# A change to a kernel

A Trainium2 kernel in raw Bass. Each change is traced through the code before it is run; then its result is given, and at the end why.

## The inputs

From the reference program:

~~~python
D_MODEL = 1024
BATCH = 1
SEQ = 2048
DEPTH = 1
CHUNK = 64
EPS = 1e-6
GDN_HEADS = 4
GDN_DK = 128
GDN_DV = 128
GDN_QK_W = GDN_HEADS * GDN_DK
GDN_V_W = GDN_HEADS * GDN_DV
CONV_WIDTH = 4
CONV_CH = 2 * GDN_QK_W + GDN_V_W
ATTN_Q_HEADS = 8
ATTN_KV_HEADS = 2
ATTN_GROUP = ATTN_Q_HEADS // ATTN_KV_HEADS
ATTN_HEAD_DIM = 64
ATTN_Q_W = ATTN_Q_HEADS * ATTN_HEAD_DIM
ATTN_KV_W = ATTN_KV_HEADS * ATTN_HEAD_DIM
WINDOW = 128
WINDOW_CHUNKS = WINDOW // CHUNK
MIX_W = GDN_V_W + ATTN_Q_W
D_FF = 4 * D_MODEL
IN_SIZES = [GDN_QK_W, GDN_QK_W, GDN_V_W, GDN_V_W, GDN_HEADS, GDN_HEADS, ATTN_Q_W, ATTN_KV_W, ATTN_KV_W]
IN_COLS = sum(IN_SIZES)
IN_SPLITS = [sum(IN_SIZES[:i + 1]) for i in range(len(IN_SIZES) - 1)]
kernel_name = 'hybrid_gdn_swa_streaming_block'
_drawn_inputs = setup_inputs
def setup_inputs(seed: int = 0) -> dict:
    key = jax.random.key(seed)
    ks = jax.random.split(key, 16)
    f32 = jnp.float32
    x = jax.random.normal(ks[0], (BATCH, SEQ, D_MODEL), f32)
    norm1_w = 1.0 + 0.02 * jax.random.normal(ks[1], (DEPTH, D_MODEL), f32)
    w_in = jax.random.normal(ks[2], (DEPTH, D_MODEL, IN_COLS), f32) * D_MODEL ** -0.5
    conv_w = jax.random.normal(ks[3], (DEPTH, CONV_WIDTH, CONV_CH), f32) * CONV_WIDTH ** -0.5
    a_log = jnp.log(jax.random.uniform(ks[4], (DEPTH, GDN_HEADS), f32, minval=1.0, maxval=16.0))
    dt = jnp.exp(jax.random.uniform(ks[5], (DEPTH, GDN_HEADS), f32,
                                    minval=float(np.log(1e-3)), maxval=float(np.log(1e-1))))
    dt_bias = dt + jnp.log(-jnp.expm1(-dt))
    gdn_norm_w = 1.0 + 0.02 * jax.random.normal(ks[6], (DEPTH, GDN_DV), f32)
    q_norm_w = 1.0 + 0.02 * jax.random.normal(ks[7], (DEPTH, ATTN_HEAD_DIM), f32)
    k_norm_w = 1.0 + 0.02 * jax.random.normal(ks[8], (DEPTH, ATTN_HEAD_DIM), f32)
    sinks = 0.5 * jax.random.normal(ks[9], (DEPTH, ATTN_Q_HEADS), f32)
    w_out = jax.random.normal(ks[10], (DEPTH, MIX_W, D_MODEL), f32) * MIX_W ** -0.5
    norm2_w = 1.0 + 0.02 * jax.random.normal(ks[11], (DEPTH, D_MODEL), f32)
    w1 = jax.random.normal(ks[12], (DEPTH, D_MODEL, D_FF), f32) * D_MODEL ** -0.5
    w2 = jax.random.normal(ks[13], (DEPTH, D_FF, D_MODEL), f32) * D_FF ** -0.5
    return {'x': x, 'norm1_w': norm1_w, 'w_in': w_in, 'conv_w': conv_w, 'a_log': a_log,
            'dt_bias': dt_bias, 'gdn_norm_w': gdn_norm_w, 'q_norm_w': q_norm_w,
            'k_norm_w': k_norm_w, 'sinks': sinks, 'w_out': w_out, 'norm2_w': norm2_w,
            'w1': w1, 'w2': w2}
def setup_inputs(seed=0):
    import zlib
    import numpy as np
    out = dict(_drawn_inputs(seed))
    spreads = {}
    factors = {'norm1_w': 3.592,
     'gdn_norm_w': 6.614,
     'q_norm_w': 8.0,
     'k_norm_w': 8.0,
     'sinks': 6.464,
     'norm2_w': 10.592}
    for name, (base, spread) in spreads.items():
        noise = np.random.default_rng([zlib.crc32(name.encode()), seed]).standard_normal(out[name].shape)
        drawn = base * np.exp(spread * noise) if base else spread * noise
        out[name] = __import__('jax').numpy.asarray(drawn.astype(out[name].dtype))
    for name, factor in factors.items():
        out[name] = (out[name] * factor).astype(out[name].dtype)
    return out
~~~

## The kernel

This version passes the check below. Parts that the changes do not touch are left out, as marked.

~~~python
import math
from contextlib import ExitStack
import numpy as np
import concourse.bass as bass
from concourse import mybir
F32 = mybir.dt.float32
F32R = mybir.dt.float32r
ALU = mybir.AluOpType
ACT = mybir.ActivationFunctionType
AX = mybir.AxisListType
P = 128
D = 1024
# ... lines 13 to 15 left out
TILES = TOK // P
KT = D // P
HEADS = 4
PAIRS = 4
STEPS = 8
HD = 64
BLOCK = 16
QUADS = 4
EARLY = 3
LEVELS = 3
# ... lines 26 to 38 left out
K_ID, K_ONE, K_MEAN, K_MEANX, K_HALF, K_CAUS, K_LEV = 0, 1, 2, 3, 4, 5, 6
N_CONST = K_LEV + 1
class Signal:
    def __init__(self, sem, per_group, credit=0, step=1):
        self.sem, self.per_group, self.credit, self.step = sem, per_group, credit, step
    def after(self, g, n):
        return g * (self.per_group * self.step) + n * self.step + self.credit
def build(nc, x, w, par, con, bias, out):
    with ExitStack() as ctx:
        def sb(name, shape, dt=F32, scope=ctx):
            return scope.enter_context(nc.sbuf_tensor(name, shape, dt))
        def signal(name, per_group, credit=0, step=1):
            return Signal(ctx.enter_context(nc.semaphore(name)), per_group, credit, step)
# ... lines 52 to 55 left out
        with ExitStack() as s:
# ... lines 57 to 59 left out
            gb = sb("gb", [P, 17 * BLOCK], F32, s)
            yb = sb("yb", [P, 64], F32, s)
            tmp = sb("tmp", [P, 512], F32, s)
        with ExitStack() as s:
            dl = sb("dl", [P, TILES, 256], F32, s)
# ... lines 65 to 84 left out
        at_ = sb("at", [P, TILES, HEADS, P])
        qk = sb("qk", [P, TILES, HEADS, P])
        xi = sb("xi", [P, TILES, HEADS, P])
        ti = sb("ti", [P, TILES, HEADS, P])
# ... lines 89 to 91 left out
        cst = sb("cst", [P, N_CONST, P])
        kn = sb("kn", [P, HD + TOK])
        row = sb("row", [64, TOK])
        bia = sb("bia", [P, 2, 2, 2, 2 * P])
        avr = sb("avr", [P, HD + TOK])
# ... lines 97 to 121 left out
        tb = sb("tb", [P, 17 * BLOCK])
        row_copy = nc.dram_tensor("row_copy", (HEADS, TOK), F32, kind="Internal").ap()
        ps = ctx.enter_context(nc.psum_tensor("ps", [P, 8, 512], F32))
# ... lines 125 to 127 left out
        ROWT = NS
        def lev(t):
            return 4 + t
        def outb(t, k):
            return 4 + 2 * (t % 2) + k
        def heads(b):
            return ps[:, b, :].rearrange("p (h c) -> p h c", h=HEADS)
        I = cst[:, K_ID, :]
        R = slice(0, 2 * HEADS)
# ... lines 137 to 139 left out
        LB, GC, NB, BIAS, DGC, EGC, CB, CD, SS, LSS, VB, EGL = (slice(4 * i, 4 * i + 4) for i in range(12))
        MAX, NMAX, SUM, SEXP, RDEN, SNK = (slice(4 * i, 4 * i + 4) for i in range(6))
        def flat(m):
            return m.rearrange("p h c -> p (h c)")
        def chunk(e):
            return slice(HD * e, HD * e + HD)
        def first_half(m, l):
            return m.rearrange("p (n two b) -> p n two b", two=2, b=BLOCK << l)[:, :, 0, :]
        def v_new(t):
            return vn[:, t % 2]
        def resid(t):
            return dl[:, 2 * (t % 2):2 * (t % 2) + 2].rearrange("p a (b c) -> p (a b) c", b=2)
        def o_root(t):
            return ti[:, t % 2]
        def mix(t):
            return ti[:, 2 + t % 2]
        def by_block(m):
# ... lines 157 to 164 stand in the diff
        diag_in = flat(xi[:, 0])
        diag_ti, diag_xi = (pts[:, n].rearrange("p e k -> p (e k)") for n in range(2))
        diag_turned = ss[:, 0].rearrange("p e k -> p (e k)")
        def blocks(m, b):
            return m[:, 0:17 * BLOCK].rearrange("p (m x) -> p m x", x=34 * b)[:, :, 0:2 * b * BLOCK].rearrange(
                "p m (r c) -> p m r c", c=BLOCK)
# ... lines 171 to 190 left out
        tb_zeroed = ctx.enter_context(nc.semaphore("tb_zeroed"))
        blk_in = signal("blk_in", 1)
        blk_ext = signal("blk_ext", 4)
        packed = signal("packed", QUADS * TILES)
# ... lines 195 to 201 stand in the diff
                   (("sq_ready", KT), ("acc_ready", KT), ("mean_done", 1), ("rt_ln", 1), ("rt_ready", 1),
                    ("hh_ready", KT), ("h_ready", KT))} for i in (1, 2))
        ht_ready = signal("ht_ready", KT)
        early_hi = signal("early_hi", EARLY)
# ... lines 206 to 230 left out
        p_y = signal("p_y", TILES * LEVELS)
        p_u = signal("p_u", TILES * LEVELS)
        p_x = signal("p_x", TILES * (LEVELS - 1))
        y_ready = signal("y_ready", TILES * LEVELS)
        t_ready = signal("t_ready", TILES * (LEVELS - 1))
        x_ready = signal("x_ready", TILES * LEVELS)
# ... lines 237 to 249 left out
        def _(sp):
# ... lines 251 to 253 left out
            sp.dma_start(cst[:, K_MEANX], con[:, K_MEANX]).then_inc(mean_loaded, 16)
# ... lines 255 to 265 left out
        def _(pool):
            def load_next(g):
                for i in range(XPARTS):
                    part = slice(i * (KT // XPARTS), (i + 1) * (KT // XPARTS))
# ... lines 270 to 273 left out
            pool.nop(nofuse=True)
            for part in (slice(0, K_MEANX), slice(K_MEANX + 1, N_CONST)):
                pool.dma_start(cst[:, part], con[:, part]).then_inc(const_loaded, 16)
            pool.wait_ge(unit_done.sem, unit_done.after(0, 1))
            pool.dma_start(bia[:], bias.rearrange("p (v j e k) -> p v j e k", v=2, j=2, e=2)).then_inc(bias_loaded, 16)
            with pool.Fori(0, GROUPS) as g:
# ... lines 280 to 287 left out
                pool.nop(nofuse=True)
                pool.dma_start(row_copy, row[HEADS:2 * HEADS, :]).then_inc(row_saved.sem, 16)
                pool.wait_ge(row_saved.sem, row_saved.after(g, 1))
                pool.nop(nofuse=True)
# ... lines 292 to 300 left out
                    nc.gpsimd.tensor_tensor(k_tile, k_tile, eg[:, t % 2], ALU.mult).then_inc(B["ks_r"].sem, 1)
                pool.wait_ge(normed.sem, normed.after(g, NORMS + 1))
                pool.nop(nofuse=True)
                nc.gpsimd.memset(ti[:], 0.0).then_inc(zeroed.sem, 1)
# ... lines 305 to 318 stand in the diff
                pool.nop(nofuse=True)
                for part in (slice(0, 2), slice(6, KT)):
                    pool.dma_start(xs[:, part], x[g, :, part]).then_inc(x_edge.sem, 16)
                pool.wait_ge(B["o2"].sem, B["o2"].after(g, TILES))
                pool.nop(nofuse=True)
                pool.dma_start(xs[:, 2:6], x[g, :, 2:6]).then_inc(x_mid.sem, 16)
                pool.wait_ge(unit_done.sem, unit_done.after(g, U_MLP + 32 + 16))
                pool.nop(nofuse=True)
                load_next((g + 1) % GROUPS)
                for m in range(KT):
                    pool.wait_ge(res.sem, res.after(g, 2 * KT + m + 1))
                    pool.nop(nofuse=True)
                    pool.dma_start(out[g, :, m], xs[:, m]).then_inc(y_stored.sem, 16)
                pool.wait_ge(y_stored.sem, y_stored.after(g, KT))
                pool.nop(nofuse=True)
# ... lines 334 to 339 left out
        def _(act):
            def split_hi(g, u, n=0, k=KT):
# ... lines 342 to 345 left out
                act.copy(w_h[:, b, 0:k], stage[:, s, 0:k]).then_inc(w_hi.sem, 1)
# ... lines 347 to 350 left out
            def root(N, g):
                act.wait_ge(N["mean_done"].sem, N["mean_done"].after(g, 1))
                act.activation(rt[:], ps[:, OV, :], ACT.Ln, bias=eps[:, 0:1]).then_inc(N["rt_ln"].sem, 1)
# ... lines 354 to 359 left out
            def n1_high(g, k):
                act.wait_ge(ht_ready.sem, ht_ready.after(g, k + 1))
                act.copy(h_h[:, k], ht[:, k % 2]).then_inc(N1["hh_ready"].sem, 1)
# ... lines 363 to 375 left out
            act.copy(k_half[:], cst[:, K_HALF, :]).then_inc(half_ready, 1)
            with act.Fori(0, GROUPS) as g:
                split_hi(g, 0, 1)
                act.wait_ge(unit_done.sem, unit_done.after(g, U_BA + 1))
                act.activation(X, ps[R, A0, :], ACT.Identity, scale=prm[R, C_SGN:C_SGN + 1],
# ... lines 381 to 392 left out
                def conv_input(i, s, split=True):
# ... lines 394 to 396 left out
                    act.copy(raw[:, s % 2, 3:], ps[:, A0 + (s + 1) % 2, :]).then_inc(raw_ready.sem, 1)
                    act.copy(raw[:, s % 2, 0:3], tail[:, i * 4 + s, :]).then_inc(raw_ready.sem, 1)
                    act.wait_ge(raw_ready.sem, raw_ready.after(g, (i * 4 + s) * 3 + 2))
                    act.nop(nofuse=True)
                    act.copy(tail[:, i * 4 + s, :], ps[:, A0 + (s + 1) % 2, TOK - 3:]).then_inc(raw_ready.sem, 1)
# ... lines 402 to 414 left out
                def gate(m):
# ... lines 416 to 418 left out
                    act.activation(zz[:, m], ps[:, A0 + (U_Z + m) % 2, :], ACT.Silu).then_inc(z_ready.sem, 1)
# ... lines 420 to 422 left out
                def norm_hi(n):
# ... lines 424 to 426 left out
                    act.nop(nofuse=True)
                    act.activation(nq_h[:, n % 2], aq[:, n - 1] if n else akr[:], ACT.Square).then_inc(nsq_hi.sem, 1)
                def norm_root(n):
                    act.wait_ge(nsum_done.sem, nsum_done.after(g, n + 1))
                    act.activation(rr[:, n % 2], ps[:, NS, :], ACT.Ln, bias=eps[:, 0:1]).then_inc(nln_done.sem, 1)
# ... lines 432 to 435 left out
                def decay(t):
# ... lines 437 to 442 left out
                    act.copy(sm[:, t, EGL].unsqueeze(2), eg[:, a, :, P - 1:P]).then_inc(B["egl"].sem, 1)
# ... lines 444 to 462 left out
                    act.activation(q2[:, t], qkvz[:, 0:4, t * P:t * P + P], ACT.Square, scale=Q_SCALE).then_inc(B["q2_r"].sem, 1)
                def pack(t):
                    wt(B["at_r"], t)
# ... lines 466 to 472 stand in the diff
                    key_log(t)
                    query_square(t)
                    delta(t)
                    row_scales(t)
                act.wait_ge(unit_done.sem, unit_done.after(g, U_AV + 1))
                act.copy(avr[:, 0:HD], avr[:, TOK:]).then_inc(vt_ready.sem, 1)
                act.wait_ge(vt_ready.sem, vt_ready.after(g, 1))
                act.copy(avr[:, HD:], ps[:, A0 + 1, :]).then_inc(copied.sem, 1)
# ... lines 481 to 484 left out
                act.copy(akr[:], ps[:, A0, :]).then_inc(copied.sem, 1)
# ... lines 486 to 489 left out
                for j in range(PAIRS):
                    act.wait_ge(unit_done.sem, unit_done.after(g, U_AQ + j + 1))
                    act.copy(aq[:, j], ps[:, A0 + (U_AQ + j) % 2, :]).then_inc(copied.sem, 1)
# ... lines 493 to 499 left out
                    if j == 3:
                        act.wait_ge(vt_sum.sem, vt_sum.after(g, 1))
                        act.copy(vt[:].rearrange("p c t k -> p c (t k)"), ps[:, PT:PT + 2, :]).then_inc(vt_ready.sem, 1)
# ... lines 503 to 505 left out
                for m in range(GATE):
# ... lines 507 to 509 left out
                        pass_pad()
                    if m == 2:
                        act.wait_ge(blk_out.sem, blk_out.after(g, 1))
                        act.wait_ge(zeroed.sem, zeroed.after(g, 1))
# ... lines 514 to 520 stand in the diff
                def exps(n):
                    b = n % 2
                    act.wait_ge(A["nmax"].sem, A["nmax"].after(g, n + 1))
                    for i in range(4):
# ... lines 525 to 528 left out
                def pt_copy(n):
                    act.wait_ge(A["p_pt"].sem, A["p_pt"].after(g, n + 1))
                    act.copy(pts[:, n % 2], heads(PT)).then_inc(A["ptc"].sem, 1)
                def att_out(t):
                    act.wait_ge(p_ov.sem, p_ov.after(g, t + 1))
# ... lines 534 to 543 stand in the diff
                             ).then_inc(x_ready.sem, 1)
                def v_copy(t):
                    wt(B["p_vv"], t)
                    act.copy(v_new(t), heads(outb(t, 1))).then_inc(B["vnc"].sem, 1)
                def out_square(t):
                    wt(B["p_oo"], t)
                    act.activation(at_[:, t], heads(outb(t, 0)), ACT.Square).then_inc(B["osq_r"].sem, 1)
# ... lines 551 to 555 left out
                def mix_hi(t):
                    wt(B["o2"], t)
                    act.copy(h_h[:, 0:4, t * P:t * P + P], mix(t)).then_inc(B["mhi"].sem, 1)
# ... lines 559 to 654 left out
        def _(dve):
# ... lines 656 to 662 left out
            def rows_low(g, n):
                own(w_lo, g, n + 1)
                cols = slice(HD, HD + 2 * HEADS)
                dve.tensor_copy(w_h[:, 0, :, cols], w_l[:, 0, :, cols].bitcast(F32)).then_inc(ba_lo.sem, 1)
            def acc_add(N, g, k):
# ... lines 668 to 670 left out
                else:
                    own(N["acc_ready"], g, k)
                    dve.tensor_tensor(acc[:], acc[:], sq[:, k % 2], ALU.add).then_inc(N["acc_ready"].sem, 1)
# ... lines 674 to 711 left out
            with dve.Fori(0, GROUPS) as g:
# ... lines 713 to 727 left out
                def taps(i, s):
# ... lines 729 to 733 left out
                    for j in range(1, 4):
                        own(tap_done, g, m * 4 + j)
                        dve.scalar_tensor_tensor(out=cy[:, s % 2], in0=raw[:, s % 2, j:j + TOK],
                                                 scalar=convw(prm, m, j), in1=cy[:, s % 2],
                                                 op0=ALU.mult, op1=ALU.add).then_inc(tap_done.sem, 1)
                        if j == 1:
                            split_lo(g, i * 4, s + 3)
                def scan(t):
                    tile = slice(t * P, t * P + P)
                    row_step(dve.tensor_tensor_scan(row[R, tile], cst[R, K_ONE, :], rw[R, 3, tile], 0.0,
                                                    ALU.mult, ALU.add))
# ... lines 745 to 749 left out
                row_step(dve.scalar_tensor_tensor(out=L, in0=X, scalar=0.0, in1=L, op0=ALU.max, op1=ALU.add))
# ... lines 751 to 758 left out
                dve.nop(nofuse=True)
# ... lines 760 to 772 left out
                def norm_apply(n):
                    dve.wait_ge(nrr_ready.sem, nrr_ready.after(g, n + 1))
                    if n == 0:
                        dve.tensor_copy(kn[:, 0:HD], kn[:, TOK:]).then_inc(normed.sem, 1)
                        own(normed, g, 1)
                    dve.scalar_tensor_tensor(out=src(n) if n else kn[:, HD:], in0=src(n),
# ... lines 779 to 782 left out
                def decay(t):
# ... lines 784 to 789 left out
                    dve.tensor_tensor(d1[:, a], row_tile(t), per_head(cst[:, K_CAUS, :]),
                                      ALU.add).then_inc(B["d2"].sem, 1)
                def diagonal(t):
                    wt(B["p_gg"], t)
                    dve.tensor_tensor(at_[:, t], heads(GRAM), per_head(I), ALU.mult).then_inc(B["dg_r"].sem, 1)
                    wt(B["dg_r"], t)
                    dve.tensor_reduce(sm[:, t, SS], at_[:, t], AX.X, ALU.add).then_inc(B["ssk"].sem, 1)
# ... lines 797 to 802 left out
                def products(t):
                    a = t % 2
                    wt(B["dt_r"], t)
                    dve.scalar_tensor_tensor(out=at_[:, t], in0=heads(GRAM), scalar=-1.0, in1=dt_[:, a],
# ... lines 807 to 809 left out
                def token_rows(t):
                    tile = slice(t * P, t * P + P)
# ... lines 812 to 824 left out
                dve.tensor_copy(sm[:, :, 0:8], ps[:, ROWT, 0:256].rearrange("p (t c) -> p t c", t=TILES)[:, :, 0:8]
# ... lines 826 to 849 left out
                def gather():
                    dve.wait_ge(packed.sem, packed.after(g, packed.per_group))
                    dve.transpose(tmp[:], diag_in).then_inc(blk_in.sem, 1)
                    own(blk_in, g, 1)
                    to = gb[:, 0:BLOCK * BLOCK].rearrange("p (j i) -> p j i", i=BLOCK)
                    both = by_block(tmp[:]).rearrange("p i b j -> p b j i")
                    block_step(dve.tensor_tensor(to, both[:, 0], prm[:, C_BLK:C_BLK + 1].unsqueeze(2).to_broadcast(
                        [P, BLOCK, BLOCK]), ALU.mult))
                    block_step(dve.scalar_tensor_tensor(out=to, in0=both[:, 1], scalar=prm[:, C_BLK + 1:C_BLK + 2], in1=to,
                                                        op0=ALU.mult, op1=ALU.add))
                def scatter():
                    rows = tb[:, 0:BLOCK * BLOCK].rearrange("p (r c) -> p r c", c=BLOCK)
                    def halves(to, m, n):
                        for b in range(2):
                            dve.tensor_tensor(by_block(to)[:, :, b], m, prm[:, C_BLK + b:C_BLK + b + 1].unsqueeze(2).to_broadcast(
                                [P, BLOCK, BLOCK]), ALU.mult).then_inc(blk_ext.sem, 1)
                        own(blk_ext, g, n)
                    halves(tmp[:], rows.rearrange("p r c -> p c r"), 2)
                    dve.transpose(diag_ti, tmp[:]).then_inc(blk_out.sem, 1)
                    halves(diag_turned, rows, 4)
                    dve.transpose(diag_xi, diag_turned).then_inc(blk_out.sem, 1)
                    split_lo(g, CONV, U_Z + 3 - CONV)
                    dve.wait_ge(zeroed.sem, zeroed.after(g, 1))
# ... lines 873 to 879 stand in the diff
                    block_step(dve.tensor_copy(blocks(tb, 1)[:, :, 1, 0], blocks(gb, 1)[:, :, 0, 1]))
                    a, x2 = blocks(gb, 2), blocks(tb, 2)
                    y, z, z2 = (m.rearrange("p (m i c) -> p m i c", i=2, c=2) for m in (yb[:, 0:16], tmp[:, 0:16], tmp[:, 16:32]))
# ... lines 883 to 887 left out
                    block_step(dve.tensor_tensor(y, y, z, ALU.add))
                    block_step(outer(z, x2[:, :, 2:4, 2], y[:, :, 0]))
                    block_step(outer(z2, x2[:, :, 2:4, 3], y[:, :, 1]))
                    block_step(dve.tensor_tensor(x2[:, :, 2:4, 0:2], z, z2, ALU.add))
                    for b in (4, 8):
# ... lines 893 to 906 left out
                        block_step(dve.tensor_reduce(y, prod, AX.X, ALU.add))
                        for m in range(n):
                            block_step(dot(m, x2[:, m, b:2 * b, b:2 * b], y[:, m].rearrange("p k c -> p c k")))
                        block_step(dve.tensor_reduce(x2[:, :, b:2 * b, 0:b], prod, AX.X, ALU.add))
# ... lines 911 to 918 left out
                def scores(n):
# ... lines 920 to 925 left out
                    dve.scalar_tensor_tensor(out=ss[:, b].rearrange("p (e i) k -> p e (i k)", e=2), in0=ps[:, SC:SC + 2, 0:2 * P],
                                             scalar=HD ** -0.5, in1=bia[:, var, j], op0=ALU.mult,
                                             op1=ALU.add).then_inc(A["ss_r"].sem, 1)
                def maximum(n):
                    b, sinks = n % 2, slice(4 * (n % 2), 4 * (n % 2) + 4)
# ... lines 931 to 936 left out
                    dve.tensor_tensor(att[:, b, SNK], att[:, b, NMAX], prm[:, C_SINK:][:, sinks], ALU.add).then_inc(A["snk"].sem, 1)
                def softmax(n):
                    b = n % 2
                    dve.wait_ge(A["es_r"].sem, A["es_r"].after(g, n + 1))
                    dve.tensor_tensor(att[:, b, RDEN], att[:, b, SUM], att[:, b, SEXP], ALU.add).then_inc(A["den_r"].sem, 1)
                    own(A["den_r"], g, n + 1)
                    dve.reciprocal(att[:, b, RDEN], att[:, b, RDEN]).then_inc(A["rden"].sem, 1)
                def att_out(t):
                    tile = slice(t * P, t * P + P)
# ... lines 946 to 948 left out
                def mask(l, t):
                    dve.wait_ge(p_y.sem, p_y.after(g, l * TILES + t + 1))
                    if l == 0 and t == 0:
                        wt(B["ks_r"], TILES - 1)
                    if l < LEVELS - 1:
                        m = dve.tensor_tensor(dl[:, t, 0:P].rearrange("p (h c) -> p h c", h=HEADS),
                                              ps[:, lev(t), 0:P].rearrange("p (h c) -> p h c", h=HEADS),
                                              cst_lev(cst, l).unsqueeze(1).to_broadcast([P, HEADS, HD // 2]), ALU.mult)
                    else:
                        m = dve.tensor_copy(dl[64:P, t], ps[64:P, lev(t), 0:256])
                    m.then_inc(y_ready.sem, 1)
                def pass_pad():
                    dve.wait_ge(w_hi.sem, w_hi.after(g, U_PAD + 1))
                    own(w_lo, g, U_PAD)
# ... lines 963 to 974 stand in the diff
                                      ALU.subtract).then_inc(B["res_r"].sem, 1)
                def new_state(t):
                    wt(B["p_su"], t)
                    wt(B["egl"], t)
                    for h in range(HEADS):
                        dve.scalar_tensor_tensor(out=state[:, (t + 1) % 2, h], in0=state[:, t % 2, h],
                                                 scalar=sm[:, t, EGL][:, h:h + 1], in1=heads(outb(t, 1))[:, h],
                                                 op0=ALU.mult, op1=ALU.add).then_inc(s_ready.sem, 1)
                def out_square(t):
                    wt(B["osq_r"], t)
                    wt(B["q2_r"], t)
                    dve.tensor_tensor(at_[:, t], at_[:, t], q2[:, t], ALU.add).then_inc(B["osq2"].sem, 1)
# ... lines 987 to 997 left out
                def mix_lo(t):
                    tile = slice(t * P, t * P + P)
# ... lines 1000 to 1070 left out
                for m in range(KT):
# ... lines 1072 to 1076 left out
                    dve.tensor_tensor(xs[:, m], ps[:, m % 2, :], xs[:, m], ALU.add).then_inc(res.sem, 1)
# ... lines 1078 to 1111 left out
                def down(half, i, s, between=()):
# ... lines 1113 to 1118 left out
                    if s % 2:
                        m = i * 2 + s // 2
                        dve.wait_ge(unit_done.sem, unit_done.after(g, u + (s + 1)))
                        dve.tensor_tensor(xs[:, m, :], ps[:, s // 2 % 2, :], xs[:, m, :], ALU.add).then_inc(res.sem, 1)
# ... lines 1123 to 1143 left out
        def _(pe):
            def mm(o, a, b, start=True, stop=True):
                return pe.matmul(o, a, b, start=start, stop=stop)
            def unit(g, u, n, bank, rhs, start=True, stop=True, first=None, order=range(KT)):
# ... lines 1148 to 1151 left out
                for k in order:
# ... lines 1153 to 1156 left out
                    last = mm(o, w_l[:, b, k], r_h(k), False, stop and k == order[-1])
                last.then_inc(unit_done.sem, 1)
# ... lines 1159 to 1162 left out
            def mean(N, g):
                pe.wait_ge(N["acc_ready"].sem, N["acc_ready"].after(g, KT))
                mm(ps[:, OV, :], cst[:, K_MEANX, :], acc[:]).then_inc(N["mean_done"].sem, 1)
            mean(N1, 0)
            pe.wait_ge(const_loaded, 32)
            with pe.Fori(0, GROUPS) as g:
# ... lines 1169 to 1172 left out
                pe.nop(nofuse=True)
                for k in range(KT):
                    n1_ready(k)
                    mm(ps[:, A0, :], w_h[:, 0, k], h_h[:, k], k == 0, False)
                    last = mm(ps[:, A0, :], w_h[:, 0, k], h_l[:, k], False, k == KT - 1)
                last.then_inc(unit_done.sem, 1)
# ... lines 1179 to 1185 left out
                def norm_sum(n):
# ... lines 1187 to 1189 left out
                    mm(ps[:, NS, :], k_half[:], nq_h[:, n % 2], True, False)
                    mm(ps[:, NS, :], k_half[:], nq_l[:, n % 2], False, True).then_inc(nsum_done.sem, 1)
# ... lines 1192 to 1195 left out
                def four(o, f, sig):
                    for h in range(HEADS):
                        last = f(o[:, h], h)
                    last.then_inc(sig.sem, 1)
                def part(i, t):
                    return qkvz[:, 4 * i:4 * i + 4, t * P:t * P + P]
                def tile_products(t):
# ... lines 1203 to 1207 left out
                    four(heads(GRAM), lambda o, h: mm(o, k[:, h], k[:, h]), B["p_gg"])
# ... lines 1209 to 1212 left out
                    four(heads(VROW), lambda o, h: pe.transpose(o, part(2, t)[:, h], I), B["p_vt"])
                    if t:
                        wt(B["kd_r"], t - 1)
                    four(heads(KROW), lambda o, h: pe.transpose(o, k[:, h], I), B["p_kt"])
                    if t:
                        wt(B["qk_r"], t - 1)
                    four(heads(KQ), lambda o, h: mm(o, k[:, h], q[:, h]), B["p_kq"])
                pe.wait_ge(row_dve.sem, row_dve.after(g, row_dve.per_group))
                pe.nop(nofuse=True)
                for t in range(TILES):
                    last = pe.transpose(ps[:, ROWT, 64 * t:64 * t + 64], row[0:64, t * P:t * P + P], cst[0:64, K_ID, 0:64])
                last.then_inc(B1["p_rowt"].sem, 1)
# ... lines 1225 to 1228 left out
                for j in range(PAIRS):
# ... lines 1230 to 1234 left out
                    if j == 3:
                        wt(B["vb_r"], TILES - 1)
                        wt(B["kd_r"], TILES - 1)
                        for c in range(2):
                            for t in range(TILES):
                                at = t * P + HD * c
                                last = pe.transpose(heads(PT + c)[:, t], avr[:, at:at + P], I)
                        last.then_inc(vt_sum.sem, 1)
                def sc(n):
# ... lines 1244 to 1250 left out
                    pe.nop(nofuse=True)
                    for i, j in enumerate(pairs):
                        for c in range(2):
                            at, own = t * P + HD * c, slice(HD * c, HD * c + HD)
                            for e in range(2):
                                r = slice(HD * e, HD * e + HD)
                                last = mm(ps[own, SC + e, i * P:i * P + P], aq[r, j, at:at + HD], kn[r, at:at + P])
                    last.then_inc(A["p_sc"].sem, 1)
# ... lines 1259 to 1270 left out
                last = pe.transpose(ps[:, PT, 0:P], I, I)
                last.then_inc(unit_done.sem, 1)
                def pt(n):
# ... lines 1274 to 1276 left out
                    four(heads(PT), lambda o, i: pe.transpose(o, pp[:, n % 2, i], I), A["p_pt"])
                def ov(n):
                    t, pairs = n // 2, slice(2 * (n % 2), 2 * (n % 2) + 2)
# ... lines 1280 to 1284 left out
                    pe.nop(nofuse=True)
                    for c in range(2):
                        q = slice(HD * c, HD * c + HD)
                        for e in range(2):
                            r = slice(HD * e, HD * e + HD)
# ... lines 1290 to 1338 stand in the diff
                    if t:
                        pe.wait_ge(s_ready.sem, s_ready.after(g, t * HEADS))
                    if t >= 2:
                        wt(B["o1"], t - 2)
                    four(heads(outb(t, 0)), lambda o, h: mm(o, part(1, t)[:, h], state[:, t % 2, h]), B["p_ks"])
                def values(t):
                    wt(B["res_r"], t)
                    pe.wait_ge(x_ready.sem, x_ready.after(g, LEVELS * TILES))
                    if t >= 2:
                        wt(B["oln"], t - 2)
                    four(heads(outb(t, 1)), lambda o, h: mm(o, xi[:, t, h], resid(t)[:, h]), B["p_vv"])
                def state_sum(t):
                    wt(B["vnc"], t)
                    four(heads(outb(t, 1)), lambda o, h: mm(o, part(3, t)[:, h], v_new(t)[:, h]), B["p_su"])
                def tile_out(t):
# ... lines 1354 to 1356 left out
                    for h in range(HEADS):
                        mm(o[:, h], state[:, t % 2, h], part(0, t)[:, h], True, False)
                        last = mm(o[:, h], v_new(t)[:, h], qk[:, t, h], False, True)
                    last.then_inc(B["p_oo"].sem, 1)
                def out_mean(t):
# ... lines 1362 to 1392 stand in the diff
                sc(5)
                values(0)
                ov(3)
# ... lines 1396 to 1422 left out
                def out_part(m, ks, start, stop):
                    pe.wait_ge(w_lo.sem, w_lo.after(g, U_OUT + m + 1))
                    o, b = ps[:, m % 2, :], m % 2
                    for k in ks:
                        mm(o, w_h[:, b, k], h_h[:, k], start and k == ks[0], False)
                        mm(o, w_h[:, b, k], h_l[:, k], False, False)
                        last = mm(o, w_l[:, b, k], h_h[:, k], False, stop and k == ks[-1])
                    return last
# ... lines 1431 to 1478 left out
                for half in range(2):
                    if half:
                        pe.wait_ge(res.sem, res.after(g, 2 * KT - 1))
                        pe.nop(nofuse=True)
# ... lines 1483 to 1486 left out
                    pe.nop(nofuse=True)
# ... lines 1488 to 1493 left out
def cst_lev(cst, l):
    return cst[:, K_LEV, 64 * l:64 * l + HD // 2]
# ... lines 1496 to 1499 left out
def constants():
    i = np.arange(P)
    c = np.zeros((P, N_CONST, P), np.float32)
    c[:, K_ID] = np.eye(P)
# ... lines 1504 to 1506 left out
    c[:, K_HALF] = (i[:, None] // HD == i[None, :] // HD) / HD
    c[:, K_CAUS] = np.where(i[:, None] <= i[None, :], 0.0, NEG)
    for l in range(LEVELS - 1):
        b = BLOCK << l
        j, k = i[(i < HD) & (i % (2 * b) < b)], i % HD
        c[:, K_LEV, 64 * l:64 * l + HD // 2] = (k[:, None] // (2 * b) == j[None, :] // (2 * b)) & (k[:, None] % (2 * b) >= b)
    q = i[:, None]
    k = np.arange(P)[None, :] + HD * (q >= HD)
    dist = np.abs(q + HD - k).astype(np.float32)
    b = np.zeros((P, 2, 2, 2, 2, P), np.float32)
    for j in range(PAIRS):
        for e in range(2):
            slope = np.float32(2.0 ** -(4 * e + j + 1))
            b[:, 0, j // 2, e, j % 2] = np.where(k >= HD, -slope * dist, NEG)
            b[:, 1, j // 2, e, j % 2] = -slope * dist
    return c.reshape(P, -1), b.reshape(P, -1)
def weight_units(w_in, w_out, w1, w2):
# ... lines 1524 to 1539 left out
    rows = list(range(512)) + [512 + HD * h + c for j in range(PAIRS) for h in (j, 4 + j) for c in range(HD)]
# ... lines 1541 to 1586 left out
~~~

## The check

Each version is built for the chip and then run in the instruction-level simulator with its race detector on. The run must end, and the outputs must be finite and agree with the reference within bounds. A version can fail by a data race, a semaphore race, a deadlock, NaN or inf, wrong values, a read of memory that it has not written, or a refusal by the build. The simulator fills memory that was never written with NaN and refuses most reads of bytes that still belong to an earlier tile. The race detector takes semaphore waits and drains, with what follows from them, as order. Queue order serves between TensorE's matmuls and transposes, except in the row-tile case below; on another engine it does not order a compute instruction's write after an earlier compute instruction's read, whatever the distance. It also counts as data races, when nothing orders them, two engines on one PSUM bank and 32-partition quadrant, reads included; two matmuls from different row tiles of one tiling mode into one bank and quadrant; and two Pool instructions in which different Q7 cores both read or both write the same 16 partitions, the cores being counted from each operand's start partition. A wait on an engine's compute instruction covers its earlier compute instructions. Most reads of SBUF or PSUM bytes last written under another tensor's name are refused, padding included.

## Change 1, to the kernel above

~~~diff
--- before.py
+++ after.py
@@ -157,8 +157,15 @@
             return m.rearrange("p (i b x) -> p i b x", b=2, x=BLOCK)
         def quadrant(n):
             return slice(32 * n, 32 * n + 32)
-        def quad(m, r):
-            return m[r][:, :, :, r].rearrange("j t h (b i) -> j i b (t h)", b=2)
+        def quad(m, rows, n):
+            return m[rows][:, :, :, quadrant(n % 2)].rearrange("j s h (b i) -> j i b (s h)", b=2)
+        def slot(t):
+            return 2 * (t % 2) + t // 2
+        def across(e, t):
+            return chunk((e + t) % 2)
+        PAIRED = ((0, 1), (2, 3))
+        t_blk, x_blk = (ti[:, 2 * n:2 * n + 2].rearrange("p t h c -> p (t h c)").rearrange(
+            "p (s h c) -> p s h c", s=TILES, h=HEADS) for n in range(2))
         late_first = list(range(EARLY, KT)) + list(range(EARLY))
         def early(m, k):
             return m[:, 16 - EARLY + k]
@@ -195,7 +202,7 @@
         blk_out = signal("blk_out", 2)
         ti_put = signal("ti_put", QUADS // 2)
         ti_added = signal("ti_added", QUADS // 2)
-        xi_put = signal("xi_put", QUADS)
+        xi_put = signal("xi_put", 2 * QUADS)
         blk = signal("blk", 19)
         zeroed = signal("zeroed", 2)
         N1, N2 = ({n: signal(f"{n}{i}", c) for n, c in
@@ -305,14 +312,17 @@
                 pool.wait_ge(blk_in.sem, blk_in.after(g, 1))
                 pool.nop(nofuse=True)
                 nc.gpsimd.memset(xi[:], 0.0).then_inc(zeroed.sem, 1)
-                pool.wait_ge(zeroed.sem, zeroed.after(g, 2))
+                pool.wait_ge(zeroed.sem, zeroed.after(g, 1))
                 pool.wait_ge(blk_out.sem, blk_out.after(g, 2))
                 pool.nop(nofuse=True)
                 for n in range(QUADS):
-                    r = quadrant(n)
-                    nc.gpsimd.tensor_copy(quad(xi, r).rearrange("j i b (t h) -> j (t h) b i", h=HEADS),
-                                          by_block(diag_xi[r]).rearrange("j i b x -> j x b i")).then_inc(xi_put.sem, 1)
-                pool.wait_ge(xi_put.sem, xi_put.after(g, QUADS))
+                    for e in range(2):
+                        part_x = slice(2 * HEADS * e, 2 * HEADS * e + 2 * HEADS)
+                        nc.gpsimd.tensor_copy(
+                            quad(x_blk[:, 2 * e:2 * e + 2], quadrant((n + 2 * e) % QUADS), n).rearrange("j i b x -> j x b i"),
+                            by_block(diag_xi[quadrant(n)])[:, :, :, part_x].rearrange("j i b x -> j x b i")
+                        ).then_inc(xi_put.sem, 1)
+                pool.wait_ge(xi_put.sem, xi_put.after(g, 2 * QUADS))
                 for n in range(STEPS):
                     probabilities(n)
                 pool.wait_ge(B["p_oo"].sem, B["p_oo"].after(g, TILES))
@@ -466,7 +476,7 @@
                     act.nop(nofuse=True)
                     for n in range(QUADS):
                         r = quadrant(n)
-                        act.copy(by_block(diag_in[r])[:, :, :, HEADS * t:HEADS * t + HEADS].rearrange("j i b h -> j h b i"),
+                        act.copy(by_block(diag_in[r])[:, :, :, HEADS * slot(t):HEADS * slot(t) + HEADS].rearrange("j i b h -> j h b i"),
                                  at_[r, t][:, :, r].rearrange("j h (b i) -> j h b i", b=2)).then_inc(packed.sem, 1)
                 def tile(t):
                     decay(t)
@@ -514,7 +524,7 @@
                         act.nop(nofuse=True)
                         for n in range(QUADS // 2):
                             r = quadrant(n)
-                            act.copy(quad(ti, r).rearrange("j i b (t h) -> j (t h) b i", h=HEADS),
+                            act.copy(quad(t_blk, r, n).rearrange("j i b x -> j x b i"),
                                      by_block(diag_ti[r]).rearrange("j i b x -> j x b i")).then_inc(ti_put.sem, 1)
                     gate(m)
                 act.preload_act_table_set("natural_log_exp_and_others")
@@ -534,10 +544,16 @@
                     act.copy(h_h[:, 4:8, t * P:t * P + P], heads(OV)).then_inc(ahi.sem, 1)
                 def flip(l, t):
                     act.wait_ge(p_x.sem, p_x.after(g, l * TILES + t + 1))
-                    for e in range(2):
-                        r = chunk(e)
-                        last = act.copy(xi[r, t, :, r], ps[r, lev(t), 0:HEADS * HD].rearrange("p (h c) -> p h c", h=HEADS))
-                    last.then_inc(x_ready.sem, 1)
+                    if l == 0:
+                        act.copy(x_blk[:, slot(t)], ps[:, lev(t), 0:HEADS * HD].rearrange("p (h c) -> p h c", h=HEADS)
+                                 ).then_inc(x_ready.sem, 1)
+                    else:
+                        if t == 0:
+                            act.wait_ge(zeroed.sem, zeroed.after(g, 2))
+                        for e in range(2):
+                            r = chunk(e)
+                            last = act.copy(xi[r, t, :, r], ps[r, lev(t), 0:HEADS * HD].rearrange("p (h c) -> p h c", h=HEADS))
+                        last.then_inc(x_ready.sem, 1)
                 def corner(t):
                     act.wait_ge(p_u.sem, p_u.after(g, 2 * TILES + t + 1))
                     act.copy(xi[0:64, t, :, 64:P], ps[0:64, lev(t), 256:512].rearrange("p (h c) -> p h c", h=HEADS)
@@ -873,7 +889,7 @@
                     own(blk_out, g, 1)
                     for n in range(QUADS // 2, QUADS):
                         r = quadrant(n)
-                        to = quad(ti, r).rearrange("j i b (t h) -> j (t h) b i", h=HEADS)
+                        to = quad(t_blk, r, n).rearrange("j i b x -> j x b i")
                         dve.tensor_tensor(to, by_block(diag_ti[r]).rearrange("j i b x -> j x b i"), to,
                                           ALU.add).then_inc(ti_added.sem, 1)
                 def block_inverse():
@@ -963,12 +979,10 @@
                     dve.sem_inc(w_lo.sem, 1)
                 def extend(l, t):
                     dve.wait_ge(p_u.sem, p_u.after(g, l * TILES + t + 1))
-                    for e in range(2):
-                        r, b = chunk(e), BLOCK << l
-                        tc = ti[r, t, :, r].rearrange("p h (n two b) -> p h n two b", two=2, b=b)[:, :, :, 0, :]
-                        u = ps[r, lev(t), 256:256 + P].rearrange("p (h n b) -> p h n b", h=HEADS, b=b)
-                        last = dve.tensor_tensor(tc, u, tc, ALU.add)
-                    last.then_inc(t_ready.sem, 1)
+                    b = BLOCK << l
+                    tc = t_blk[:, slot(t)].rearrange("p h (n two b) -> p h n two b", two=2, b=b)[:, :, :, 0, :]
+                    u = ps[:, lev(t), 256:256 + P].rearrange("p (h n b) -> p h n b", h=HEADS, b=b)
+                    dve.tensor_tensor(tc, u, tc, ALU.add).then_inc(t_ready.sem, 1)
                 def residual(t):
                     wt(B["p_ks"], t)
                     dve.tensor_tensor(resid(t), qkvz[:, 8:12, t * P:t * P + P], heads(outb(t, 0)),
@@ -1290,49 +1304,60 @@
                             last = mm(heads(OV)[r, pairs, q], vt[:, c, t, r], pts[:, n % 2, 2 * e:2 * e + 2, q])
                     if n % 2:
                         last.then_inc(p_ov.sem, 1)
-                def masked(l, t):
-                    if l:
-                        pe.wait_ge(x_ready.sem, x_ready.after(g, (l - 1) * TILES + t + 1))
-                    elif t == 0:
+                def masked(l, pair):
+                    for t in pair:
+                        if l:
+                            pe.wait_ge(x_ready.sem, x_ready.after(g, (l - 1) * TILES + t + 1))
+                    if l == 0 and pair[0] == 0:
                         pe.wait_ge(ti_put.sem, ti_put.after(g, QUADS // 2))
                         pe.wait_ge(ti_added.sem, ti_added.after(g, QUADS // 2))
                         wt(B["at_r"], TILES - 1)
-                    elif t == 2:
+                    elif l == 0:
                         pe.wait_ge(z_ready.sem, z_ready.after(g, GATE))
-                    o = ps[:, lev(t), 0:256]
-                    pe.nop(nofuse=True)
-                    if l < LEVELS - 1:
-                        for h in range(HEADS):
-                            for e in range(2):
-                                r = chunk(e)
-                                last = mm(o[r, 32 * h:32 * h + 32].rearrange("p (n b) -> p n b", b=BLOCK << l),
-                                          at_[r, t, h, r], first_half(ti[r, t, h, r], l))
-                        last.then_inc(p_y.sem, 1)
-                    else:
-                        four(o[64:P].rearrange("p (h c) -> p h c", h=HEADS),
-                             lambda o, h: mm(o, at_[0:64, t, h, 64:P], ti[0:64, t, h, 0:64]), p_y)
-                def update(l, t):
-                    pe.wait_ge(y_ready.sem, y_ready.after(g, l * TILES + t + 1))
-                    if l == 0 and t == 0:
-                        pe.wait_ge(xi_put.sem, xi_put.after(g, QUADS))
-                    o = ps[:, lev(t), 256:512].rearrange("p (h c) -> p h c", h=HEADS)
-                    pe.nop(nofuse=True)
-                    if l < LEVELS - 1:
-                        for h in range(HEADS):
-                            for e in range(2):
-                                r = chunk(e)
-                                last = mm(ps[r, lev(t), 256 + 32 * h:288 + 32 * h], xi[r, t, h, r], dl[r, t, 32 * h:32 * h + 32])
-                        last.then_inc(p_u.sem, 1)
-                    else:
-                        four(o[0:64], lambda o, h: mm(o, dl[64:P, t, 64 * h:64 * h + 64], xi[64:P, t, h, 64:P]), p_u)
-                def turn(l, t):
-                    pe.wait_ge(t_ready.sem, t_ready.after(g, l * TILES + t + 1))
                     pe.nop(nofuse=True)
                     for h in range(HEADS):
                         for e in range(2):
-                            r = chunk(e)
-                            last = mm(ps[r, lev(t), HD * h:HD * h + HD], ti[r, t, h, r], cst[r, K_ID, r])
-                    last.then_inc(p_x.sem, 1)
+                            for t in pair:
+                                o = ps[across(e, t), lev(t), 32 * h:32 * h + 32].rearrange("p (n b) -> p n b", b=BLOCK << l)
+                                last = mm(o, at_[chunk(e), t, h, chunk(e)], first_half(t_blk[chunk(e), slot(t), h], l))
+                                if h == HEADS - 1 and e:
+                                    last.then_inc(p_y.sem, 1)
+                def update(l, pair):
+                    for t in pair:
+                        pe.wait_ge(y_ready.sem, y_ready.after(g, l * TILES + t + 1))
+                    if l == 0 and pair[0] == 0:
+                        pe.wait_ge(xi_put.sem, xi_put.after(g, 2 * QUADS))
+                    pe.nop(nofuse=True)
+                    for h in range(HEADS):
+                        for e in range(2):
+                            for t in pair:
+                                r = across(e, t)
+                                last = mm(ps[chunk(e), lev(t), 256 + 32 * h:288 + 32 * h], x_blk[r, slot(t), h],
+                                          dl[r, t, 32 * h:32 * h + 32])
+                                if h == HEADS - 1 and e:
+                                    last.then_inc(p_u.sem, 1)
+                def turn(l, pair):
+                    for t in pair:
+                        pe.wait_ge(t_ready.sem, t_ready.after(g, l * TILES + t + 1))
+                    pe.nop(nofuse=True)
+                    for h in range(HEADS):
+                        for e in range(2):
+                            for t in pair:
+                                r = chunk(e)
+                                o = across(e, t) if l == 0 else r
+                                last = mm(ps[o, lev(t), HD * h:HD * h + HD], t_blk[r, slot(t), h], cst[r, K_ID, r])
+                                if h == HEADS - 1 and e:
+                                    last.then_inc(p_x.sem, 1)
+                def corner_masked(t):
+                    pe.wait_ge(x_ready.sem, x_ready.after(g, (LEVELS - 2) * TILES + t + 1))
+                    pe.nop(nofuse=True)
+                    four(ps[64:P, lev(t), 0:256].rearrange("p (h c) -> p h c", h=HEADS),
+                         lambda o, h: mm(o, at_[0:64, t, h, 64:P], t_blk[0:64, slot(t), h]), p_y)
+                def corner_update(t):
+                    pe.wait_ge(y_ready.sem, y_ready.after(g, (LEVELS - 1) * TILES + t + 1))
+                    pe.nop(nofuse=True)
+                    four(ps[0:64, lev(t), 256:512].rearrange("p (h c) -> p h c", h=HEADS),
+                         lambda o, h: mm(o, dl[64:P, t, 64 * h:64 * h + 64], xi[64:P, t, h, 64:P]), p_u)
                 def key_states(t):
                     wt(B["ks_r"], t)
                     pe.wait_ge(x_ready.sem, x_ready.after(g, (LEVELS - 1) * TILES + 2 * (t % 2) + 1))
@@ -1362,31 +1387,31 @@
                     wt(B["osq2"], t)
                     pe.wait_ge(s_ready.sem, s_ready.after(g, (t + 1) * HEADS))
                     mm(ps[:, outb(t, 1), :], cst[:, K_MEAN, :], flat(at_[:, t])).then_inc(B["p_on"].sem, 1)
-                for t in range(TILES):
-                    masked(0, t)
+                for pair in PAIRED:
+                    masked(0, pair)
                 sc(1)
-                for t in range(TILES):
-                    update(0, t)
-                for t in range(TILES):
-                    turn(0, t)
-                for t in range(TILES):
-                    masked(1, t)
+                for pair in PAIRED:
+                    update(0, pair)
+                for pair in PAIRED:
+                    turn(0, pair)
+                for pair in PAIRED:
+                    masked(1, pair)
                 sc(2)
                 pt(0)
-                for t in range(TILES):
-                    update(1, t)
+                for pair in PAIRED:
+                    update(1, pair)
                 ov(0)
                 sc(3)
                 pt(1)
-                for t in range(TILES):
-                    turn(1, t)
+                for pair in PAIRED:
+                    turn(1, pair)
                 ov(1)
                 for t in range(TILES):
-                    masked(2, t)
+                    corner_masked(t)
                 sc(4)
                 pt(2)
                 for t in range(TILES):
-                    update(2, t)
+                    corner_update(t)
                 key_states(0)
                 pt(3)
                 ov(2)
~~~

### Trace

1. Hunks in order.
- Helpers: `quad(m, rows, n)`, `slot(t)` (0→0, 1→2, 2→1, 3→3), `across(e, t)`, `PAIRED`. `t_blk` is `ti[:, 0:2]` and `x_blk` is `ti[:, 2:4]`, each viewed as [P, 4, 4, 64].
- `xi_put` per group goes from 4 to 8.
- Pool: the `zeroed` wait drops from 2 to 1; eight copies from `diag_xi` into `x_blk`.
- ACT `pack`: column group by `slot(t)`.
- ACT copy of quadrants 0, 1 into `t_blk`.
- ACT `flip`: level 0 writes `x_blk`; level 1 writes `xi` after `zeroed` 2.
- DVE add of quadrants 2, 3 into `t_blk`.
- DVE `extend`: one full-partition add.
- PE `masked`, `update`, `turn` by pair; new `corner_masked`, `corner_update`; banks `lev(t)` = 4..7.
- PE schedule calls by pair.

2. Shapes. `ti[:, 0:2]` holds 2·4·128 = 1024 columns = 4·4·64. `quad(t_blk, r, n)` takes 32 columns at 32·(n%2); `(s h)` merges because the s stride 256 equals 4·64. After the rearrange it is [32, 16, 2, 16], matching `by_block(diag_ti[r])`. The Pool form has s = 2, so x = 8, matching `part_x` of width 8. Quadrant n keeps its diagonal block at column 32·(n%2) of the 64-wide chunk, which is where it belongs.

3. Layout. Slots 0, 1 are tiles 0, 2, where `across(e, t)` = `chunk(e)`; slots 2, 3 are tiles 1, 3, swapped. The Pool copy with e = 1 sends quadrant n to (n+2)%4: 0→2, 1→3, 2→0, 3→1, a swap of halves. `masked` writes tile 1's chunk 0 to partitions 64:128; `mask` copies it to `dl` in place, and `cst_lev` depends on `i % HD`, so the swap leaves the mask valid. `update` reads `x_blk[r]` and `dl[r]` with r = `across(e, t)` and writes `chunk(e)`, unswapped, as `extend` needs. `turn(0)` writes swapped for `x_blk`; `turn(1)` writes straight for `xi`. The data flow agrees throughout.

4. Do two row tiles meet in one bank and quadrant within `masked`? For tile 0, bank 4: e = 0 rows 0:64 → partitions 0:64; e = 1 rows 64:128 → 64:128. Tile 1, bank 5: rows 0:64 → 64:128; rows 64:128 → 0:64. Each quadrant sees one row tile inside the call.

5. Across calls? Bank 5, partitions 0:64: `masked(0)` row tile 64; `update(0)` e = 0, r = 64:128, row tile 64; `turn(0)` o = 0:64 for e = 1, row tile 64; `masked(1)`, `update(1)` again 64. `turn(1)` uses row tile 0 there. It first waits `t_ready` l·4+t+1 = 6, raised by `extend(1, 1)` after `p_u` 6, which covers the earlier PE instructions. `corner_masked(1)` writes 64:128 from row tile 0 where `turn(1)` used row tile 64; it waits `x_ready` 6, raised by `flip(1, 1)` after `p_x` 6. `corner_update(t)` waits `y_ready` 8+t+1, which follows `p_y`. All three transitions are ordered by waits.

6. Counts. At h = 3, e = 1 the increments come t by t: `p_y` 1, 2 then 3, 4; level 1 gives 5..8; `four` in the corners gives 9..12 = TILES·LEVELS. `p_u` likewise; `p_x` 8. `x_ready` keeps one increment per `flip`. When tile 0's increment fires, tile 1's last matmul is still in bank 5 while DVE reads bank 4, a different bank. Each `masked(l, pair)` waits `x_ready` for both tiles, so ACT has left both banks. `xi_put` is 8 at producer and both waits. No cycle appears unless ACT and DVE call order, which is left out, differs from t order.

7. Who writes `ti` first? `nc.gpsimd.memset(ti[:], 0.0)` raises `zeroed` 1. Pool waits `zeroed.after(g, 1)` before writing `x_blk`; ACT and DVE wait the same value. All bytes of `t_blk` and `x_blk` carry the name `ti`. Pool and ACT/DVE write disjoint halves of `ti`. `flip(0, t)` overwrites `x_blk[:, slot(t)]` after `p_x`, behind `update(0)`'s reads. `xi` is zeroed before `flip(1, 0)` by the added wait; later flips follow it on ACT and are writes after an observed wait.

8. Later users of `ti`: `o_root(t)` overlays `t_blk`, `mix(t)` overlays `x_blk`. The last reads are `corner_masked` and `update(1)`, earlier on PE than `p_oo`, which `out_square` waits on. The writer lines are left out; the printed `p_oo` wait points toward order.

9. The Pool copies, by Q7 core. The Trainium skill, GPSIMD Engine Reference, warns that consecutive Pool instructions are no barrier between cores. The check counts two Pool instructions where different cores both read or both write the same 16 partitions, cores counted from each operand's start partition. Trips in order:
- n=0, e=0: read 0:32, write 0:32.
- n=0, e=1: read 0:32, write 64:96.
- n=1: read 32:64, writes 32:64 and 96:128.
- n=2, e=0: read 64:96, write 64:96; e=1: write 0:32.
- n=3: read 96:128, writes 96:128 and 32:64.
Counted from each operand's start, every operand is 32 partitions starting at a quadrant, served by cores 0 and 1. Partitions 0:16 are written by core 0 both at (0,0) and (2,1); 64:80 by core 0 both at (0,1) and (2,0). Reads of `diag_xi[quadrant(n)]` use the same start for both e. No pair of different cores arises among the copies.

10. Against the memsets. `memset(ti[:])` uses cores 0..7 from partition 0 and is covered by the `zeroed` 1 wait. `memset(xi[:])` also starts at partition 0 and writes 32:48 with core 2, 64:80 with core 4. The removed wait was `zeroed.after(g, 2)`, the one that covered this memset. The remaining waits are `zeroed` 1 and `blk_out` 2; `blk_out` 2 comes from DVE's second transpose in `scatter`, and DVE there waits only `zeroed.after(g, 1)`, after that increment. Nothing printed orders `memset(xi)` before the copies. The copy (0,1) writes partitions 64:80 with core 0, while the memset writes them with core 4; copy (1,0) writes 32:48 with core 0 against core 2. The bytes differ (`ti` against `xi`), but the rule as stated names the same 16 partitions, not the same bytes.

11. Does the rule need byte overlap? The statement includes both-read pairs, which are harmless by data, so it reads as a port-level rule on partitions. A wait on `xi_put` 8 comes only after the copies. In the old code the `zeroed` 2 wait closed exactly this pair.

12. Legality of Pool operands with different start partitions (read 0:32, write 64:96): the Trainium skill does not say that such a copy is refused; its extended-reach table gives cores 0, 1 access to all quadrants. Access patterns are 4-D as before.

13. Weighing. Values, counts and row-tile order close in steps 3 to 7. The open fault is step 10: the unwaited `memset(xi[:])` and the following Pool copies write the same 16 partitions from different Q7 cores, on every schedule, in group 0. It closes only if the detector demands overlapping bytes. A refusal of the cross-quadrant copy ranks below. The forecast is a data race.

Verdict before the run: it fails with a data race (chance of passing: 35 in 100).

### Result

The version failed with a data race.

~~~text
RaceCondition: Serialization hazard (Pool instruction with Q7 core 4 writing SBUF partitions 64-79 then Pool instruction with Q7 core 0 writing SBUF partitions 64-79): the earlier instruction is Pool instruction #24 and engine Pool is only synchronized with Pool instructions through #23 when the current instruction issues; two Q7 cores both reading, or both writing, the same 16 SBUF partitions at the same time can corrupt data and hang the Pool engine (seen on trn2 hardware). Make the Pool engine wait for the earlier instruction's completion before it issues the current one.
Earlier instruction:
I-204 :  PL Memset out=[dt.float32@xi_set:[[2048, 128], [1, 2048]]] mode=Const constant=0  update:S[zeroed]++1
Current instruction:
I-215 :  PL TensorCopy out=[dt.float32@ti_set+132608:[[2048, 32], [64, 8], [1, 32]]] in=[dt.float32@pts_set+520:[[1024, 32], [1, 8], [16, 2], [32, 16]]]  update:S[xi_put]++1
~~~

## Trying a fix

Step 10 found it: #24 is `memset(xi[:])`, whose core 4 writes partitions 64-79; the current copy is n = 0, e = 1, whose destination starts at partition 64 and so uses core 0. Pool is synchronized only through #23, because its wait on `zeroed` fell from 2 to 1.

~~~diff
--- before.py
+++ after.py
@@ -313,5 +313,5 @@
                 pool.nop(nofuse=True)
                 nc.gpsimd.memset(xi[:], 0.0).then_inc(zeroed.sem, 1)
-                pool.wait_ge(zeroed.sem, zeroed.after(g, 1))
+                pool.wait_ge(zeroed.sem, zeroed.after(g, 2))
                 pool.wait_ge(blk_out.sem, blk_out.after(g, 2))
                 pool.nop(nofuse=True)
~~~

The second `zeroed` increment belongs to `memset(xi[:])`, so all eight copies issue after it completes. Both increments precede the wait on Pool, so no cycle arises and no count changes. All copy operands start at a multiple of 32 and span 32 partitions, so copies sharing 16 partitions use the same core. The paired layout stays. The remaining risk is a fault in the paired PE calls or in ACT order, which the first stop could have hidden; steps 3 to 7 make that unlikely. Chance of passing: 87 in 100.

The patched version passed the check.

The run confirms that the wait on both `zeroed` increments cures the fault under this check; the patched version was not run on a chip. It gives up only the shortened Pool wait: the copies into `x_blk` may no longer issue while `memset(xi[:])` runs. The paired PE calls and the split of `ti` stay, and the eight copies passed with no wait between them. No other printed Pool wait was weakened.

## Why change 1 failed

The rule stands in the check: two Pool instructions in which different Q7 cores both read or both write the same 16 partitions need a wait or an explicit drain between them, even when they touch different tensors. Before the change, `zeroed.after(g, 2)` supplied it. `blk_out.after(g, 2)` does not, since in the printed lines DVE raises it before its own wait on `zeroed`.

The Trainium skill, GPSIMD Engine Reference, says consecutive Pool instructions are no barrier. The message reports corruption and hangs seen on trn2.

The trace in hindsight. Step 10 decided it, naming the dropped `zeroed.after(g, 2)` wait and the reported pair.

Step 11 is false in "harmless by data": the message says two cores both reading can also corrupt data and hang Pool. Step 12 leaned on the extended-reach table, which its page calls irrelevant for `tensor_tensor` and `iota`, where each core works on its native 16 partitions.

The result settles step 13's doubt: no byte overlap is needed (`xi` against `ti`). The refusal it ranked second did not come; the patched version keeps the cross-quadrant copies. Its pass also bears out, under this check, step 9's finding of no conflict among the copies, which still issue back to back.

Step 6 is too wide in "Each `masked(l, pair)` waits `x_ready`": at l = 0 the code has no such wait and waits on `ti_put`, `ti_added` and `at_r`, or on `z_ready`, instead. Step 7 is too wide in "Pool and ACT/DVE write disjoint halves of `ti`": that holds for the copies and the add before the levels, but `flip(0, t)` on ACT writes `x_blk`, the half that Pool writes. Steps 6 and 8 rested on left-out lines, and TILES = 4 was inferred.

To carry over. When a change weakens a Pool wait because a later Pool instruction now uses another tensor, count the Q7 cores of both instructions from each operand's start partition. If different cores both read or both write the same 16 partitions, that wait, or another wait or an explicit drain that covers the earlier instruction's completion, is still needed.
